# A change to a kernel

A Trainium2 kernel in raw Bass. Each change is traced through the code before it is run; then its result is given, and at the end why.

## The inputs

From the reference program:

~~~python
D_MODEL = 1024
BATCH = 1
SEQ = 512
DEPTH = 2
N_MIXERS = 2
N_HGRN_LAYERS = (DEPTH + 1) // 2
N_ATTN_LAYERS = DEPTH // 2
HGRN_EXPAND = 128
HGRN_HEADS = D_MODEL // HGRN_EXPAND
HGRN_KEY_DIM = HGRN_EXPAND
HGRN_VAL_DIM = D_MODEL // HGRN_HEADS
HGRN_QK_WIDTH = HGRN_HEADS * HGRN_KEY_DIM
HGRN_V_WIDTH = HGRN_HEADS * HGRN_VAL_DIM
HGRN_IN_WIDTH = 2 * HGRN_QK_WIDTH + 2 * HGRN_V_WIDTH
HGRN_CHUNK = 64
ATTN_HEAD_DIM = 128
DILATED_GROUPS = ((128, 1), (512, 4), (2048, 16))
HEADS_PER_GROUP = 4
N_GROUPS = len(DILATED_GROUPS)
ATTN_HEADS = HEADS_PER_GROUP * N_GROUPS
ATTN_WIDTH = ATTN_HEADS * ATTN_HEAD_DIM
ROPE_THETA = 10000.0
D_FF = ((8 * D_MODEL // 3 + 255) // 256) * 256
NORM_EPS = 1e-6
DEPTH_2 = 1
D_RNN = D_MODEL
RG_HEADS = 4
RG_BLOCK = D_RNN // RG_HEADS
RG_C = 8.0
CONV4_WIDTH = 4
D_CONV = D_MODEL
CONV3_WIDTH = 3
D_FF_2 = ((8 * D_MODEL + 3 * 256 - 1) // (3 * 256)) * 256
PLE_DIM = 256
EPS = 1e-6
W_IN = sum(IN_SPLITS)
_drawn_inputs = setup_inputs
def setup_inputs(seed=0):
    out = dict(first_inputs(seed))
    for name, value in second_inputs(seed + 1).items():
        if name != "x":
            out[name + "_2"] = value
    return out
def setup_inputs(seed=0):
    import zlib
    import numpy as np
    out = dict(_drawn_inputs(seed))
    spreads = {}
    factors = {'hgrn_out_norm': 3.08,
     'b_rg_r_2': 61.482,
     'b_rg_i_2': 32.893,
     'g_ple_2': 7.301,
     'norm_ffn': 3.586,
     'attn_w_qkv': 3.229,
     'attn_w_out': 3.226}
    for name, (base, spread) in spreads.items():
        noise = np.random.default_rng([zlib.crc32(name.encode()), seed]).standard_normal(out[name].shape)
        drawn = base * np.exp(spread * noise) if base else spread * noise
        out[name] = __import__('jax').numpy.asarray(drawn.astype(out[name].dtype))
    for name, factor in factors.items():
        out[name] = (out[name] * factor).astype(out[name].dtype)
    return out
~~~

## The kernel

This version passes the check below. Parts that the changes do not touch are left out, as marked.

~~~python
from contextlib import ExitStack
import itertools
import numpy as np
import concourse.bass as bass
from concourse import mybir
F32 = mybir.dt.float32
F32R = mybir.dt.float32r
U8 = mybir.dt.uint8
ALU = mybir.AluOpType
ACT = mybir.ActivationFunctionType
AX_X = mybir.AxisListType.X
P = 128
S = 512
DM = 1024
KC = DM // P
# ... lines 16 to 22 left out
PANEL = 2048
HALF = PANEL // KC
# ... lines 25 to 28 left out
ATT_SCALE = 128 ** -0.5
# ... lines 30 to 41 left out
def panel_plan():
    at, first = 0, {}
# ... lines 44 to 49 left out
        first[name] = at
        at += n
    first["end"] = at
    return first
def group_plan():
    at, first = 0, {}
    for name, n in (("f", 4), ("q", 4), ("i", 4), ("g", 4), ("hgrn_out", 4),
# ... lines 57 to 59 left out
                    ("rx", 4), ("cx", 8), ("rg", 8), ("bg", 8), ("yg", 8), ("rg_out", 4),
                    ("up2", FT), ("down2", 4), ("ple", 4), ("gate", 4)):
        first[name] = at
        at += n
    return first
# ... lines 65 to 71 stand in the diff
PAN = panel_plan()
GRP = group_plan()
PAIRS = HG // 2
STEPS = len(LEVELS) + 1
def mixer_order():
# ... lines 77 to 81 left out
MIX = mixer_order()
HOUT = len(MIX)
# ... lines 84 to 96 left out
        self.eng, self.sem, self.base, self.k, self.i, self.per = eng, sem, 0, 0, None, 0
# ... lines 98 to 104 left out
    def link(self, ins):
        self.step(ins)
        self.settle()
# ... lines 108 to 117 left out
def build(nc, wall, x_t, p_t, vecs_d, ident_d, cs_d, lmask_d, amask_d, sel_d, out_t):
    with ExitStack() as ctx:
# ... lines 120 to 122 left out
        def sem(name):
            return ctx.enter_context(nc.semaphore(name))
        h = sb("h", [P, KC, S])
        raw = sb("raw", [P, 2, PANEL])
        w_hi = sb("w_hi", [P, 2, PANEL], F32R)
        w_lo = sb("w_lo", [P, 2, PANEL], F32R)
# ... lines 129 to 131 left out
        ssq = sb("ssq", [P, S])
# ... lines 133 to 135 left out
        rstd = sb("rstd", [P, S])
        rcol = sb("rcol", [P, 2 * TT])
        ones_r = sb("ones_r", [P, P], F32R)
        ones = ones_r[:].bitcast(F32)
# ... lines 140 to 157 left out
        def place(name, where, unit, shape, dt=F32):
            return nc.alloc_sbuf_tensor_at(name, shape, dt, offset=region[where] + int(unit * UNIT))
        u_hi = place("u_hi", "u", 0, [P, KC, S], F32R)
        u_lo = place("u_lo", "u", KC, [P, KC, S], F32R)
# ... lines 162 to 171 left out
        gate = place("gate", "a", 36, [P, 4, S])
# ... lines 173 to 204 left out
        asq = place("asq", "a", 40, [P, 2, S])
        gel = place("gel", "a", 42, [P, 2, S])
        side = place("side", "a", 0, [P, KC, S])
        sgate = place("sgate", "a", 8, [P, KC, S])
# ... lines 209 to 214 stand in the diff
        MS = PB[4]
        def pair(g):
            return PB[2 * (g % 2)], PB[2 * (g % 2) + 1]
        def token_bank(n_th, t):
            return PB[6 + t] if n_th == 0 and t < 2 else PB[(2, 3, 6, 7)[t]] if n_th == 2 else PB[t]
# ... lines 220 to 225 left out
        out_stored = sem("out_stored")
        hi_ready = sem("hi_ready")
        lo_ready = sem("lo_ready")
        panel_done = sem("panel_done")
        group_free = sem("group_free")
# ... lines 231 to 235 left out
        h_ready = sem("h_ready")
        sq_ready = sem("sq_ready")
        sum_added = sem("sum_added")
# ... lines 239 to 243 left out
        rstd_ready = sem("rstd_ready")
        gains_joined = sem("gains_joined")
        first_loaded = [[sem(f"first_loaded{p}_{n}") for n in range(len(FIRST_PIECES))] for p in range(2)]
# ... lines 247 to 269 left out
        pin_ready = sem("pin_ready")
# ... lines 271 to 336 left out
        lam_exp = sem("lam_exp")
        lb_exp = sem("lb_exp")
        lb_in = sem("lb_in")
        pf_ready = sem("pf_ready")
# ... lines 341 to 351 stand in the diff
        def vec(first, j):
            return vecs[:, first + j:first + j + 1]
        def vec_i(first, i, step, s):
            return vecs[:, bass.ds(i * step + (first + s), 1)]
# ... lines 356 to 434 left out
        def lrow(g):
            return ssq[0:GH, :] if g == 2 else sq[0:GH, g, :]
# ... lines 437 to 444 left out
            return s_ab[hd % 2][:].rearrange("p n c -> p (n c)")[:, at:at + TT * CUT]
        def by_tile(t):
            return t.rearrange("p (r a) -> p r a", r=TT)
        def qk_banks(g, t):
# ... lines 449 to 460 stand in the diff
            return [PB[n] for n in ((0, 1), (2, 3), (6, 7), (4, 5))[t]]
        block = ctx.enter_context(nc.Block())
        @block.sync
        def _(sp):
            def load_panels(a, b):
                n = (b - a) // 2
                with sp.Fori(0, n) as i:
                    for s in range(2):
                        sp.wait_ge(lo_ready, i * 2 + (a + s - 1))
                        sp.dma_start(raw[:, (a + s) % 2, :], wall[i * 2 + (a + s)]).then_inc(raw_loaded[(a + s) % 2], 16)
                if (b - a) % 2:
                    sp.wait_ge(lo_ready, b - 2)
                    sp.dma_start(raw[:, (b - 1) % 2, :], wall[b - 1]).then_inc(raw_loaded[(b - 1) % 2], 16)
# ... lines 474 to 479 left out
            sp.dma_start(h[:, 0, :], x_v[:, 0, :]).then_inc(x0_loaded, 16)
            first_weights(0)
            sp.dma_start(h[:, 1, :], x_v[:, 1, :]).then_inc(x_loaded[0], 16)
            first_weights(1)
            for j in range(1, KC // 2):
                sp.dma_start(h[:, 2 * j:2 * j + 2, :], x_v[:, 2 * j:2 * j + 2, :]).then_inc(x_loaded[j], 16)
                first_weights(j + 1)
            for n in range(2, 4):
                sp.dma_start(raw[:, n % 2, :], wall[MIX[n]]).then_inc(raw_loaded[n % 2], 16)
            sp.dma_start(ident[:], ident_d).then_inc(const_loaded, 16)
            sp.dma_start(amask[:], amask_d).then_inc(const_loaded, 16)
            sp.dma_start(lmask_f[:], lmask_d).then_inc(const_loaded, 16)
            sp.wait_ge(consts_ready, 2)
            for a in (0, FAC_LO):
                sp.dma_start(sel[a:a + GH, :, :], sel_d).then_inc(const_loaded, 16)
            for n in range(4, HOUT):
                sp.wait_ge(lo_ready, n - 1)
                sp.dma_start(raw[:, n % 2, :], wall[MIX[n]]).then_inc(raw_loaded[n % 2], 16)
            load_panels(HOUT, PAN["a0"] + 2)
            sp.wait_ge(panel_done, PAN["a0"])
            sp.dma_start(cs[:], cs_d).then_inc(cs_loaded, 16)
            load_panels(PAN["a0"] + 2, PAN["attn_out"] + 2)
            sp.wait_ge(pv_done, GH)
            sp.wait_ge(qk_ready, 12)
            for n in range(TT):
                sp.wait_ge(v2_taken, n + 1)
                for b in range(TT if n < TT - 1 else 2):
                    sp.dma_start(av_moved[n][CUT * b:CUT * (b + 1), :], av[b::TT, 2, n, :])                        .then_inc(v_moved if n < TT - 1 else last_v_moved, 16)
            load_panels(PAN["attn_out"] + 2, PAN["down2"] + 4)
            sp.wait_ge(act_ready, 3 * FT)
            sp.dma_start(un[:], p_t.rearrange("(k p) s -> p k s", p=P)).then_inc(p_loaded, 16)
            load_panels(PAN["down2"] + 4, PAN["ple"])
            for p in range(PAN["ple"], PAN["end"]):
                at = PAN["end"] - 1 if p == PAN["ple"] else p - 1
# ... lines 514 to 527 stand in the diff
                q = p if i is None else i * 2 + p
                pool.wait_ge(hi_ready, q + 1)
                for k in range(PANEL // S):
                    c = slice(k * S, (k + 1) * S)
                    ins = nc.gpsimd.tensor_tensor(w_lo[:, s, c], raw[:, s, c], w_hi[:, s, c].bitcast(F32),
                                                  ALU.subtract)
                ins.then_inc(lo_ready, 1)
            def lo_panels(a, b):
                n = (b - a) // 2
                with pool.Fori(0, n) as i:
                    for s in range(2):
                        lo(a + s, (a + s) % 2, i)
                if (b - a) % 2:
                    lo(b - 1, (b - 1) % 2)
            def lo_piece(p, a, b):
                s = p % 2
                if a == 0:
                    pool.wait_ge(hi_ready, p + 1)
# ... lines 546 to 548 left out
                if b == 4:
                    ins.then_inc(lo_ready, 1)
            def out_pieces(p, a, b):
                s = p % 2
                if a == 0:
                    pool.wait_ge(hi_ready, p + 1)
# ... lines 555 to 558 left out
                if b == 4:
                    pool.wait_ge(out_lo, 4 * (p - HOUT) + 4)
                    pool.sem_inc(lo_ready, 1)
# ... lines 562 to 596 left out
            for p in range(PAIRS):
# ... lines 598 to 631 left out
                else:
                    for l in range(1, STEPS):
                        fold_keys(p, l)
                        if l == 3:
                            head_lower(2 * p - 2)
                        if l in (3, 4):
                            out_pieces(HOUT, 2 * l - 6, 2 * l - 4)
                        elif l == 6:
# ... lines 640 to 653 stand in the diff
            def af(out, in_, func, **k):
                return nc.scalar.activation(out, in_, func, **k)
            def conv(p, i=None, step=2):
                s = p % 2
                if i is None:
                    act.wait_ge(raw_loaded[s], 16 * (p // 2))
                    if p >= 4:
                        act.wait_ge(panel_done, p - 1)
                else:
                    act.wait_ge(raw_loaded[s], i * (8 * step) + 16 * (p // 2))
                    act.wait_ge(panel_done, i * step + (p - 1))
                af(w_hi[:, s, :], raw[:, s, :], ACT.Copy).then_inc(hi_ready, 1)
            def squares(m, j):
                if m == 7:
                    af(sq8[:, j, :], h[:, j, :], ACT.Square).then_inc(sq_ready, 1)
                    return
                for a in range(2 if m == TWIN else 1):
                    n = SQ0[m] + (2 * j + a if m == TWIN else j)
                    if n >= 2:
                        act.wait_ge(sum_added, n - 1)
                    k = {"scale": vec(GAIN[m], j)} if a else {}
                    af(sq[:, n % 2, :], h[:, j, :], ACT.Square, **k).then_inc(sq_ready, 1)
            def gain_of(m, j):
                return vec(GAIN[m] + (KC if m == TWIN else 0), j)
            def upper(m, j):
# ... lines 679 to 681 left out
                else:
                    act.wait_ge(h_ready, KC * (m - 1 if m <= TWIN else m) + j + 1)
                if m == TWIN and j == 0:
                    act.wait_ge(gains_joined, 1)
                af(u_hi[:, j, :], h[:, j, :], ACT.Copy, scale=gain_of(m, j)).then_inc(uhi_ready, 1)
            def upper_sums(m):
                for a in range(2 if m == TWIN else 1):
                    act.wait_ge(sum_added, SQ0[m] + (2 * KC - 1 + a if m == TWIN else KC))
                    af(sum_hi[a][:], (ssq2 if a else ssq)[:], ACT.Copy).then_inc(sum_upper, 1)
            def norm_scale(m):
                act.wait_ge(ms_ready, m + 1)
                if m == TWIN:
                    ch.link(af(rstd2[:], MS[:], ACT.Ln, bias=eps[:, 0:1], scale=1.0 / DM))
                    af(rstd2[:], rstd2[:], ACT.Exp, scale=-0.5).then_inc(r4_ready, 1)
                    act.wait_ge(t5_ready, 1)
                    ch.link(af(rstd[:], sq[:, 0, :], ACT.Ln, bias=eps[:, 0:1], scale=1.0 / DM))
                    af(rstd[:], rstd[:], ACT.Exp, scale=-0.5).then_inc(r5_ready, 1)
# ... lines 699 to 861 left out
            def exps(hd):
                act.wait_ge(max_ready, hd + 1)
                r = 4 * (hd % 2)
                for n in range(TT):
# ... lines 866 to 868 left out
                    if hd < GH and n:
                        ins = af(s_ab[1][:, n, :], s_ab[1][:, n, :], ACT.Exp, bias=cols[:, r + 1, n:n + 1],
                                 scale=ATT_SCALE, accum_out=cols[:, r + 3, n:n + 1])
# ... lines 872 to 994 left out
            for s in range(2):
                for q in range(4):
# ... lines 997 to 1000 left out
                    for c in range(2):
# ... lines 1002 to 1004 left out
                        else:
                            if j >= 2:
                                act.wait_ge(xi_ready, j - 1)
                            af(un[:, c, :], rg_banks(q)[c][:], ACT.Sigmoid, bias=vec(V_BI, j)).then_inc(ig_ready, 1)
                    if s == 0:
                        ins.then_inc(group_free, 1)
                    else:
                        act.wait_ge(ig_ready, 2 * q + 2)
                        act.sem_inc(group_free, 1)
# ... lines 1014 to 1020 left out
            for j in range(KC):
# ... lines 1022 to 1024 left out
                af(sq[:, s, :], rr[:, j, :], ACT.Tanh, scale=spl[:, 0, j:j + 1]).then_inc(decay_ready, 1)
                af(asq[:, s, :], rr[:, j, :], ACT.Exp, scale=spl[:, 5, j:j + 1]).then_inc(decay_ready, 1)
                af(rr[:, j, :], rr[:, j, :], ACT.Exp, scale=spl[:, 4, j:j + 1]).then_inc(decay_ready, 1)
                conv(PAN["bg"] + j + 2)
                act.wait_ge(bin_ready, j + 1)
                af(un[:, s, :], un[:, s, :], ACT.Tanh, scale=0.5).then_inc(sgc_ready, 1)
# ... lines 1031 to 1035 left out
            for j in range(KC):
                s = j % 2
                if j < KC - 1:
                    conv(PAN["yg"] + j + 2)
                act.wait_ge(yin_ready, 2 * j + 2)
                af(sq[:, s, :], sq[:, s, :], ACT.Gelu_apprx_tanh).then_inc(gel_ready, 1)
                af(un[:, s, :], un[:, s, :], ACT.Tanh, scale=0.5).then_inc(gel_ready, 1)
                if j == KC - 1:
                    conv(PAN["yg"] + j + 2)
                act.wait_ge(merged_ready, j + 1)
                af(m_hi[:, j, :], un[:, s, :], ACT.Copy, scale=0.5).then_inc(mhi_ready, 1)
            residual(PAN["rg_out"], 1, 5)
            ffn(2, 5)
            for q in range(4):
                if q < 3:
                    act.wait_ge(side_done, q + 1)
# ... lines 1052 to 1069 stand in the diff
                    af(sgate[:, j, :], sgate[:, j, :], ACT.Tanh, scale=0.5).then_inc(sgate_ready, 1)
# ... lines 1071 to 1107 stand in the diff
            tt, ts, stt = nc.vector.tensor_tensor, nc.vector.tensor_scalar, nc.vector.scalar_tensor_tensor
            cp = nc.vector.tensor_copy
            def lower(m, j):
                dve.wait_ge(uhi_ready, KC * m + j + 1)
                stt(u_lo[:, j, :], h[:, j, :], vec(GAIN[m] + (KC if m == TWIN else 0), j), u_hi[:, j, :].bitcast(F32),
                    ALU.mult, ALU.subtract).then_inc(u_ready, 1)
            def sums(m, j):
                for a in range(2 if m == TWIN else 1):
                    n = SQ0[m] + (2 * j + a if m == TWIN else j)
                    total = ssq2 if a else ssq
                    dve.wait_ge(sq_ready, n + 1)
                    if j == 0:
                        ins = cp(total[:], sq[:, n % 2, :])
                    else:
                        dve.wait_ge(sum_added, n)
                        ins = tt(total[:], total[:], sq[:, n % 2, :], ALU.add)
                    ins.then_inc(sum_added, 1)
            def residual(p0, g0, per, r, m):
                for q in range(4):
                    dve.wait_ge(panel_done, p0 + per * (q + 1))
                    for c in range(2):
                        j = 2 * q + c
                        tt(h[:, j, :], h[:, j, :], pair(g0 + q)[c][:], ALU.add).then_inc(h_ready, 1)
                    dve.wait_ge(h_ready, KC * r + 2 * q + 2)
                    dve.sem_inc(group_free, 1)
# ... lines 1133 to 1136 left out
                for a in range(2 if m == TWIN else 1):
                    dve.wait_ge(sum_upper, splits_before(m) + a + 1)
                    if m == TWIN:
                        dve.wait_ge(sum_added, SQ0[m] + 2 * KC)
                    tt(sum_lo[a][:], (ssq2 if a else ssq)[:], sum_hi[a][:].bitcast(F32), ALU.subtract)\
                        .then_inc(sum_split, 1)
            def scaled_pair(g, tiles, ready, before):
                for c in range(2):
                    tt(tiles[c], pair(g)[c][:], rstd[:], ALU.mult).then_inc(ready, 1)
                dve.wait_ge(ready, before + 2)
                dve.sem_inc(group_free, 1)
            def ffn(f, r, m):
                dve.wait_ge(rstd_ready, m + 1)
# ... lines 1150 to 1398 left out
            for p in range(TWO_LEVELS, PAIRS):
                for l in range(1, STEPS):
                    last = p == PAIRS - 1 and l == STEPS - 1
# ... lines 1402 to 1642 left out
            for j in range(KC):
                s, g = j % 2, GRP["bg"] + j
                dve.wait_ge(decay_ready, 3 * j + 3)
                stt(m2[:, j, :], asq[:, s, :], 1.0, sq[:, s, :], ALU.add, ALU.mult).then_inc(m2_ready, 1)
                dve.wait_ge(panel_done, PAN["bg"] + j + 1)
                tt(un[:, s, :], pair(g)[1][:], rstd[:], ALU.mult).then_inc(bin_ready, 1)
                tt(gel[:, s, :], pair(g)[0][:], rstd[:], ALU.mult).then_inc(group_free, 1)
                if j >= 4:
                    scan(j - 4)
                dve.wait_ge(group_free, g + 3)
# ... lines 1653 to 1655 left out
            for j in range(KC):
                s, g = j % 2, GRP["yg"] + j
                dve.wait_ge(panel_done, PAN["yg"] + j + 1)
                tt(sq[:, s, :], pair(g)[0][:], rstd[:], ALU.mult).then_inc(yin_ready, 1)
                tt(un[:, s, :], pair(g)[1][:], rstd[:], ALU.mult).then_inc(yin_ready, 1)
                dve.wait_ge(yin_ready, 2 * j + 2)
                dve.sem_inc(group_free, 1)
# ... lines 1663 to 1665 left out
                ch.link(stt(un[:, s, :], un[:, s, :], 1.0, sq[:, s, :], ALU.add, ALU.mult))
                ch.link(tt(un[:, s, :], un[:, s, :], rr[:, j, :], ALU.mult))
                tt(un[:, s, :], un[:, s, :], cc[:, j, :], ALU.add).then_inc(merged_ready, 1)
                dve.wait_ge(mhi_ready, j + 1)
                stt(m_lo[:, j, :], un[:, s, :], 0.5, m_hi[:, j, :].bitcast(F32), ALU.mult, ALU.subtract)\
                    .then_inc(mg_ready, 1)
            dve.wait_ge(h_ready, 5 * KC)
            residual(PAN["rg_out"], GRP["rg_out"], 1, 5, 5)
            ffn(2, 6, 5)
            def gated(j, n, cut):
                dve.wait_ge(sgate_ready, n + 1)
# ... lines 1677 to 1687 stand in the diff
                    tt(sgate[:, 2 * q + c, :], pair(g)[c][:], rstd[:], ALU.mult).then_inc(pin_ready, 1)
                dve.wait_ge(pin_ready, 2 * q + 2)
                if q == 0:
                    dve.wait_ge(group_free, GRP["gate"] + 2)
                dve.sem_inc(group_free, 1)
# ... lines 1693 to 1741 stand in the diff
                return nc.tensor.matmul(out, lhsT, rhs, start=start, stop=stop, skip_group_check=True)
            def at(c, i, step):
                return c if i is None else i * step + c
            def panel(p, g, x_hi, x_lo, i=None, pstep=2, gstep=2, ks=tuple(range(KC)), first=True, last=True,
                      inputs=None, m=None, banks=None, norm_at=None, late=False, beside=None, free=None):
                s, nk = p % 2, len(ks)
                banks = banks or pair(g)
                w = [t[:, s, :].rearrange("p (k c) -> p k c", c=HALF) for t in (w_hi, w_lo)]
                pe.wait_ge(hi_ready, at(p + 1, i, pstep))
                if first and free:
                    pe.wait_ge(*free)
                elif first:
                    pe.wait_ge(group_free, at(g + 1, i, gstep))
                if late:
                    ks, last_k, last = ks[:-1], ks[-1], False
                for n, k in enumerate(ks):
                    if m is not None and n == nk // 2 and norm_at is None:
                        norm(m)
                    if beside is not None:
                        beside(n)
                    if inputs is not None:
                        pe.wait_ge(inputs[0], inputs[1] + k + 1)
                    for c in range(2):
                        mm(banks[c][:], w[0][:, n, c * P:(c + 1) * P], x_hi[:, k, :], first and n == 0, False)
                        mm(banks[c][:], w[0][:, n, c * P:(c + 1) * P], x_lo[:, k, :], False, False)
                if norm_at is not None:
                    norm(m)
                if beside is not None:
                    beside(nk)
                pe.wait_ge(lo_ready, at(p + 1, i, pstep))
                for c in range(2):
                    for n, k in enumerate(ks):
                        ins = mm(banks[c][:], w[1][:, n, c * P:(c + 1) * P], x_hi[:, k, :], False,
                                 last and n == nk - 1)
                if late:
                    pe.wait_ge(inputs[0], inputs[1] + last_k + 1)
                    for c in range(2):
                        for a, (v, x) in enumerate(((w[0], x_hi), (w[0], x_lo), (w[1], x_hi))):
                            ins = mm(banks[c][:], v[:, nk - 1, c * P:(c + 1) * P], x[:, last_k, :], False, a == 2)
                ins.then_inc(panel_done, 1)
# ... lines 1782 to 1801 left out
            def project(name, n, x_hi, x_lo, m=None):
                first = 0
                if m is not None:
                    first = 2
# ... lines 1806 to 1822 left out
            def by_tokens(p0, g, n_th, tile_of, beside=None):
                for s in range(2):
                    p = p0 + s
                    w = [t[:, p % 2, :].rearrange("p (k c) -> p k c", c=S) for t in (w_hi, w_lo)]
                    pe.wait_ge(hi_ready, p + 1)
                    pe.wait_ge(lo_ready, p + 1)
                    for t in range(TT):
                        if s == 0 and t % 2 == 0 and n_th == 2:
                            pe.wait_ge(qk_ready, 2 + t // 2)
                        elif s == 0 and t % 2 == 0 and (n_th or t):
                            pe.wait_ge(group_free, g + t // 2 + 1)
# ... lines 1834 to 1844 left out
            def norm(m):
                if 0 < m < 7:
                    for a, bank in enumerate((MS, PB[5]) if m == TWIN else (MS,)):
                        pe.wait_ge(sum_split, splits_before(m) + a + 1)
                        mm(bank[:], ones_r[:], sum_hi[a][:], True, False)
                        ins = mm(bank[:], ones_r[:], sum_lo[a][:], False, True)
                else:
                    pe.wait_ge(sum_added, SQ0[m] + KC)
                    ins = mm(MS[:], ones[:], ssq[:])
                if m == 0:
                    for t in range(TT):
                        ins = mm(PB[5][:, t:t + 1], near(ssq, t), ones[:, 0:1])
                ins.then_inc(ms_ready, 1)
            def token_columns():
                pe.wait_ge(rstd_ready, 3)
                for k in range(2 * TT):
                    tile_of = (near, far)[k // TT]
                    ins = nc.tensor.transpose(PB[5][:, k * CUT:(k + 1) * CUT], tile_of(rstd[0:CUT, :], k % TT),
# ... lines 1863 to 1897 stand in the diff
                return t[:, n::TT]
            def ffn(f, m):
                project(f"up{f}", FT, u_hi, u_lo, m)
                residual(f"down{f}", act_hi, act_lo, (0, 8, 16, FT), (act_ready, FT * f))
            pe.sem_inc(group_free, 2)
            pe.wait_ge(consts_ready, 1)
            for n in range(WARM):
                ins = mm(near(PB[5], n % TT), ones[:], ones[:])
# ... lines 1906 to 1908 left out
            def k_step(n, k, x_hi, x_lo):
                w = [t[:, n % 2, :].rearrange("p (k c) -> p k c", c=HALF) for t in (w_hi, w_lo)]
                if k == 0:
                    if n < HOUT:
                        pe.wait_ge(lo_ready, n + 1)
                    pe.wait_ge(group_free, n + 1)
# ... lines 1915 to 1920 left out
            def out_step(n, k):
                pe.wait_ge(oh_ready, k + 1)
                pe.wait_ge(out_lo, 4 * (n - HOUT) + k // 2 + 1)
# ... lines 1924 to 2191 left out
            for s in range(2):
                p = PAN["rg"] + s
                w = [t[:, p % 2, :].rearrange("p (k c) -> p k c", c=HALF) for t in (w_hi, w_lo)]
                pe.wait_ge(lo_ready, p + 1)
                for q in range(4):
                    g = GRP["rg"] + 4 * s + q
                    pe.wait_ge(group_free, g - 1)
# ... lines 2199 to 2206 left out
            project("bg", KC, u_hi, u_lo)
            project("yg", KC, u_hi, u_lo)
            residual("rg_out", m_hi, m_lo, (0, KC), (mg_ready, 0), late=True)
            ffn(2, 5)
            p = PAN["ple"]
            w = [t[:, p % 2, :].rearrange("p (k c) -> p k c", c=DM) for t in (w_hi, w_lo)]
            pe.wait_ge(lo_ready, p + 1)
            pe.wait_ge(pf_ready, 1)
            for q in range(4):
                if q != 2:
# ... lines 2217 to 2235 stand in the diff
def _panel(w, ks, cols):
    t = np.asarray(w).reshape(-1, P, w.shape[-1])[list(ks)][:, :, cols]
    t = t.transpose(1, 0, 2).reshape(P, -1)
    return np.pad(t, ((0, 0), (0, PANEL - t.shape[1])))
def _panels(i):
    def cols(*starts):
        return np.concatenate([np.arange(c, c + P) for c in starts])
    def whole(w, first, n):
        return [_panel(w, range(KC), cols(first + 256 * k, first + 256 * k + P)) for k in range(n)]
    def paired(w, a, b, n):
        return [_panel(w, range(KC), cols(a + P * k, b + P * k)) for k in range(n)]
    def by_tokens(w, first, n):
        return [_panel(w, range(4 * s, 4 * s + 4), np.arange(first + S * k, first + S * (k + 1)))
                for k in range(n) for s in range(2)]
    def cut(w, cuts):
# ... lines 2251 to 2291 left out
    return np.eye(P, dtype=np.float32), cs.astype(np.float32), lmask, amask.astype(np.float32), sel
# ... lines 2293 to 2305 left out
    out = nc.dram_tensor("out_t", (DM, S), F32, kind="ExternalOutput").ap()
# ... lines 2307 to 2309 left out
~~~

## The check

Each version is built for the chip and then run in the instruction-level simulator with its race detector on. The run must end, and the outputs must be finite and agree with the reference within bounds. A version can fail by a data race, a semaphore race, a deadlock, NaN or inf, wrong values, a read of memory that it has not written, or a refusal by the build. The simulator fills memory that was never written with NaN and refuses most reads of bytes that still belong to an earlier tile.

## Change 1, to the kernel above

~~~diff
--- before.py
+++ after.py
@@ -65,7 +65,7 @@
 SQ0 = [KC * m for m in range(5)] + [KC * (m + 1) for m in range(5, 8)]
 GAIN = [V_NORM + KC * m for m in range(5)] + [V_NORM + KC * (m + 1) for m in range(5, 8)]
 TWIN = 4
-OUT_SPLIT = 6
+HALVED = 4
 WARM = 10
 def splits_before(m):
     return m - 1 + (m > TWIN)
@@ -209,6 +209,8 @@
         sq8 = place("sq8", "a", 16, [P, KC, S])
         sum_hi = [place(f"sum_hi{a}", where, 0, [P, S], F32R) for a, where in enumerate(("sq", "un"))]
         sum_lo = [place(f"sum_lo{a}", where, 1, [P, S], F32R) for a, where in enumerate(("sq", "un"))]
+        kept_hi = place("kept_hi", "a", 24, [P, 2, P], F32R)
+        kept_lo = place("kept_lo", "a", 25, [P, 2, P], F32R)
         p_hi = place("p_hi", "ssq2", 0, [P, 2, S], F32R)
         p_lo = place("p_lo", "un", 0, [P, 2, S], F32R)
         PB = [ctx.enter_context(nc.psum_tensor(f"bank{i}", [P, S], F32)) for i in range(8)]
@@ -341,11 +343,11 @@
         sgate_ready = sem("sgate_ready")
         gate_done = sem("gate_done")
         side_done = sem("side_done")
-        gained = sem("gained")
+        kept_upper = sem("kept_upper")
+        kept_lower = sem("kept_lower")
         last_part = sem("last_part")
-        rstd_out = sem("rstd_out")
+        late_side = sem("late_side")
         out_ready = sem("out_ready")
-        out_ready_pool = sem("out_ready_pool")
         def wait_apart(eng, s, value):
             eng.wait_ge(s, value)
             eng.sem_inc(waits_apart, 1)
@@ -449,12 +451,18 @@
             return (PB[6], PB[7]) if (g, t) == (0, 2) else (PB[0], PB[1]) if (g, t) == (0, 3) else pair(GRP[f"a{g}"] + t)
         def rg_banks(q):
             return [PB[n] for n in ((4, 5), (6, 7), (0, 1), (2, 3))[q]]
+        def side_weights(w):
+            return w[:, PAN["ple"] % 2, :].rearrange("p (k c) -> p k c", c=DM)
         def tokens(t):
             return slice(t * S // 2, (t + 1) * S // 2)
-        def part_bank(t, c):
-            return PB[5 + c] if t else pair(GRP["gate"] + 3)[c]
+        def part_bank(t, j):
+            if t and j < 6:
+                return PB[j + 1]
+            return pair(GRP["gate"] + (2 if t else j // 2))[j % 2]
         def sum_bank(t):
             return PB[7] if t else MS
+        def parts_before(t, j):
+            return HALVED * t + j
         def ple_banks(q):
             return (PB[5], PB[6]) if q == 2 else pair(GRP["ple"] + q)
         def rx_banks(t):
@@ -514,14 +522,10 @@
                 sp.wait_ge(lo_ready, p - 1)
                 sp.dma_start(raw[:, p % 2, :], wall[at]).then_inc(raw_loaded[p % 2], 16)
             out_v = out_t.rearrange("(k p) s -> p k s", p=P)
-            stores = ((0, 0, 2), (0, 2, 4), (0, 6, 8), (0, 4, 6), (1, 0, 2), (1, 2, 4), (1, 6, 8), (1, 4, 6))
-            for t, a, b in stores:
-                if a < OUT_SPLIT:
-                    sp.wait_ge(out_ready, OUT_SPLIT * t + b)
-                else:
-                    sp.wait_ge(out_ready_pool, (KC - OUT_SPLIT) * (t + 1))
+            for t, a, b in ((0, 0, 2), (0, 2, 4), (0, 4, 6), (0, 6, 8), (1, 0, 1), (1, 2, 4), (1, 6, 8)):
+                sp.wait_ge(out_ready, KC * t + b)
                 sp.dma_start(out_v[:, a:b, tokens(t)], h[:, a:b, tokens(t)]).then_inc(out_stored, 16)
-            sp.wait_ge(out_stored, 16 * len(stores))
+            sp.wait_ge(out_stored, 16 * 9)
         @block.gpsimd
         def _(pool):
             def lo(p, s, i=None):
@@ -640,14 +644,11 @@
                             out_pieces(HOUT + 1, 0, 1)
                             head_lower(2 * p - 1)
             out_pieces(HOUT + 1, 1, 4)
-            lo_panels(HOUT + 2, PAN["end"])
-            for t in range(2):
-                pool.wait_ge(gained, OUT_SPLIT + 2 * (t + 1))
-                pool.wait_ge(rstd_out, t + 1)
-                pool.wait_ge(h_ready, KC * 7 + 10)
-                for j in range(OUT_SPLIT, KC):
-                    x = h[:, j, tokens(t)]
-                    nc.gpsimd.tensor_tensor(x, x, rstd[:, tokens(t)], ALU.mult).then_inc(out_ready_pool, 1)
+            lo_panels(HOUT + 2, PAN["ple"] + 1)
+            pool.wait_ge(lo_ready, PAN["ple"] + 1)
+            nc.gpsimd.tensor_copy(kept_lo[:], side_weights(w_lo)[:, :, 7 * P:8 * P]).then_inc(kept_lower, 1)
+            pool.wait_ge(kept_lower, 1)
+            lo_panels(PAN["ple"] + 1, PAN["end"])
         @block.scalar
         def _(act):
             ch = Chain(act, act_chain)
@@ -1052,18 +1053,22 @@
                 else:
                     act.wait_ge(panel_done, PAN["ple"] + 1)
                 for c in range(2):
-                    ins = af(side[:, 2 * q + c, :], ple_banks(q)[c][:], ACT.Copy)
+                    cut = tokens(0) if (q, c) == (3, 1) else slice(0, S)
+                    ins = af(side[:, 2 * q + c, cut], ple_banks(q)[c][:, cut], ACT.Copy)
                     if q == 0 and c == 0:
                         act.wait_ge(group_free, GRP["ple"] + 2)
                 ins.then_inc(group_free, 1)
                 if q == 1:
                     upper_sums(6)
+                elif q == 2:
+                    act.wait_ge(hi_ready, PAN["ple"] + 1)
+                    af(kept_hi[:], side_weights(w_hi)[:, :, 7 * P:8 * P], ACT.Copy).then_inc(kept_upper, 1)
+                    act.wait_ge(kept_upper, 1)
             conv(PAN["gate"] + 1)
             norm_scale(6)
             nc.scalar.preload_act_table_set("exp_and_others")
-            for q in range(3):
-                if q < 2:
-                    conv(PAN["gate"] + q + 2)
+            for q in range(HALVED // 2):
+                conv(PAN["gate"] + q + 2)
                 for c in range(2):
                     j = 2 * q + c
                     act.wait_ge(pin_ready, j + 1)
@@ -1071,37 +1076,41 @@
                 for j in (2 * q, 2 * q + 1):
                     act.wait_ge(h_ready, KC * 7 + j + 1)
                     squares(7, j)
-            def part_gate(t, c):
-                act.wait_ge(pin_ready, 6 + 2 * t + c + 1)
-                x = sgate[:, 6 + c, tokens(t)]
+            def part_gate(t, j):
+                act.wait_ge(pin_ready, parts_before(t, j) + 1)
+                x = sgate[:, j, tokens(t)]
                 af(x, x, ACT.Tanh, scale=0.5).then_inc(sgate_ready, 1)
-            def part_square(t, c):
-                act.wait_ge(h_ready, KC * 7 + 6 + 2 * t + c + 1)
-                af(sq8[:, 6 + c, tokens(t)], h[:, 6 + c, tokens(t)], ACT.Square).then_inc(sq_ready, 1)
+            def part_square(t, j):
+                act.wait_ge(h_ready, KC * 7 + parts_before(t, j) + 1)
+                af(sq8[:, j, tokens(t)], h[:, j, tokens(t)], ACT.Square).then_inc(sq_ready, 1)
             def last_log(t):
                 act.wait_ge(ms_ready, 8 + t)
                 ch.link(af(rstd[:, tokens(t)], sum_bank(t)[:, tokens(t)], ACT.Ln, bias=eps[:, 0:1], scale=1.0 / DM))
             def last_factor(t):
                 af(sum_bank(t)[:, tokens(t)], rstd[:, tokens(t)], ACT.Exp, scale=-0.5).then_inc(rstd_ready, 1)
-            def last_factor_out(t):
-                act.wait_ge(rstd_ready, 8 + t)
-                af(rstd[:, tokens(t)], rstd[:, tokens(t)], ACT.Exp, scale=-0.5).then_inc(rstd_out, 1)
-            part_gate(0, 0)
-            part_gate(0, 1)
-            part_square(0, 0)
-            part_square(0, 1)
-            part_gate(1, 0)
+            for j in (4, 6):
+                part_gate(0, j)
+                part_gate(0, j + 1)
+                part_square(0, j)
+                part_square(0, j + 1)
+            part_gate(1, 4)
             nc.scalar.preload_act_table_set("natural_log_exp_and_others")
+            part_square(1, 4)
             last_log(0)
             last_factor(0)
-            part_square(1, 0)
             nc.scalar.preload_act_table_set("exp_and_others")
-            part_gate(1, 1)
-            last_factor_out(0)
+            part_gate(1, 5)
+            part_square(1, 5)
+            part_gate(1, 6)
+            part_square(1, 6)
+            part_gate(1, 7)
             nc.scalar.preload_act_table_set("natural_log_exp_and_others")
             last_log(1)
             last_factor(1)
-            last_factor_out(1)
+            for a, b in ((1, 2), (4, 6)):
+                act.wait_ge(out_ready, KC + b)
+                act.dma_start(out_t.rearrange("(k p) s -> p k s", p=P)[:, a:b, tokens(1)], h[:, a:b, tokens(1)])\
+                    .then_inc(out_stored, 16)
         @block.vector
         def _(dve):
             ch = Chain(dve, dve_chain)
@@ -1677,11 +1686,16 @@
                 x = sgate[:, j, cut]
                 ch.link(stt(x, x, 1.0, side[:, j, cut], ALU.add, ALU.mult))
                 stt(h[:, j, cut], x, 0.5, h[:, j, cut], ALU.mult, ALU.add).then_inc(h_ready, 1)
-            def last_gain(j, n, cut):
+            def last_sums(j, n, cut):
                 dve.wait_ge(sq_ready, SQ0[7] + n + 1)
-                ts(h[:, j, cut], h[:, j, cut], vec(GAIN[7], j), None, ALU.mult).then_inc(gained, 1)
+                if j == 0:
+                    ins = cp(ssq[:], sq8[:, j, :])
+                else:
+                    dve.wait_ge(sum_added, SQ0[7] + n)
+                    ins = tt(ssq[:, cut], ssq[:, cut], sq8[:, j, cut], ALU.add)
+                ins.then_inc(sum_added, 1)
             dve.wait_ge(rstd_ready, 7)
-            for q in range(3):
+            for q in range(HALVED // 2):
                 g = GRP["gate"] + q
                 dve.wait_ge(panel_done, PAN["gate"] + q + 1)
                 for c in range(2):
@@ -1693,49 +1707,53 @@
                 for j in (2 * q, 2 * q + 1):
                     gated(j, j, slice(0, S))
                 for j in (2 * q, 2 * q + 1):
-                    dve.wait_ge(sq_ready, SQ0[7] + j + 1)
-                    if j == 0:
-                        ins = cp(ssq[:], sq8[:, j, :])
-                    else:
-                        dve.wait_ge(sum_added, SQ0[7] + j)
-                        ins = tt(ssq[:], ssq[:], sq8[:, j, :], ALU.add)
-                    ins.then_inc(sum_added, 1)
-                    last_gain(j, j, slice(0, S))
-            def part_scaled(t, c):
-                dve.wait_ge(last_part, 2 * t + c + 1)
-                tt(sgate[:, 6 + c, tokens(t)], part_bank(t, c)[:, tokens(t)], rstd[:, tokens(t)], ALU.mult)\
+                    last_sums(j, j, slice(0, S))
+            def part_scaled(t, j):
+                dve.wait_ge(last_part, parts_before(t, j) - HALVED + 1)
+                tt(sgate[:, j, tokens(t)], part_bank(t, j)[:, tokens(t)], rstd[:, tokens(t)], ALU.mult)\
                     .then_inc(pin_ready, 1)
-            def part_gated(t, c):
-                gated(6 + c, 6 + 2 * t + c, tokens(t))
-            def part_gain(t, c):
-                last_gain(6 + c, 6 + 2 * t + c, tokens(t))
+            def part_gated(t, j):
+                gated(j, parts_before(t, j), tokens(t))
+            def part_sums(t, j):
+                last_sums(j, parts_before(t, j), tokens(t))
+            def late_gated():
+                dve.wait_ge(sgate_ready, parts_before(1, 7) + 1)
+                dve.wait_ge(late_side, 1)
+                x = sgate[:, 7, tokens(1)]
+                ch.link(stt(x, x, 1.0, part_bank(0, 7)[:, tokens(1)], ALU.add, ALU.mult))
+                stt(h[:, 7, tokens(1)], x, 0.5, h[:, 7, tokens(1)], ALU.mult, ALU.add).then_inc(h_ready, 1)
             def last_square():
-                dve.wait_ge(h_ready, KC * 7 + 10)
+                dve.wait_ge(h_ready, KC * 7 + parts_before(1, 7) + 1)
                 x = h[:, 7, tokens(1)]
                 tt(sq8[:, 7, tokens(1)], x, x, ALU.mult).then_inc(sq_ready, 1)
             def part_out(t, a, b):
-                dve.wait_ge(gained, 6)
                 dve.wait_ge(rstd_ready, 8 + t)
+                dve.wait_ge(sq_ready, SQ0[7] + parts_before(t, 7) + 1)
                 for j in range(a, b):
                     x = h[:, j, tokens(t)]
-                    tt(x, x, sum_bank(t)[:, tokens(t)], ALU.mult).then_inc(out_ready, 1)
-            part_scaled(0, 0)
-            part_scaled(0, 1)
-            part_gated(0, 0)
-            part_gated(0, 1)
-            part_scaled(1, 0)
-            part_gated(1, 0)
-            part_gain(0, 0)
-            part_gain(0, 1)
-            part_out(0, 0, 3)
-            part_scaled(1, 1)
-            part_out(0, 3, 4)
-            part_gated(1, 1)
+                    stt(x, x, vec(GAIN[7], j), sum_bank(t)[:, tokens(t)], ALU.mult, ALU.mult).then_inc(out_ready, 1)
+            for j in (4, 6):
+                part_scaled(0, j)
+                part_scaled(0, j + 1)
+                part_gated(0, j)
+                part_gated(0, j + 1)
+                part_sums(0, j)
+                part_sums(0, j + 1)
+            part_scaled(1, 4)
+            part_gated(1, 4)
+            part_sums(1, 4)
+            part_scaled(1, 5)
+            part_out(0, 0, 4)
+            part_gated(1, 5)
+            part_scaled(1, 6)
+            part_out(0, 4, 6)
+            part_gated(1, 6)
+            part_sums(1, 5)
+            part_out(0, 6, 8)
+            part_scaled(1, 7)
+            late_gated()
             last_square()
-            part_out(0, 4, OUT_SPLIT)
-            part_gain(1, 0)
-            part_gain(1, 1)
-            part_out(1, 0, OUT_SPLIT)
+            part_out(1, 0, 8)
         @block.tensor
         def _(pe):
             def mm(out, lhsT, rhs, start=True, stop=True):
@@ -1863,35 +1881,53 @@
                                               ident[0:CUT, 0:CUT])
                 ins.then_inc(columns_done, 1)
             def last_sum(t):
-                pe.wait_ge(sum_added, SQ0[7] + 6)
-                mm(sum_bank(t)[:, tokens(t)], ones[:], ssq[:, tokens(t)], True, False)
-                for c in range(2):
-                    pe.wait_ge(sq_ready, SQ0[7] + 6 + 2 * t + c + 1)
-                    ins = mm(sum_bank(t)[:, tokens(t)], ones[:], sq8[:, 6 + c, tokens(t)], False, c == 1)
+                left = (6, 7) if t else ()
+                pe.wait_ge(sum_added, SQ0[7] + (10 if t else 8))
+                ins = mm(sum_bank(t)[:, tokens(t)], ones[:], ssq[:, tokens(t)], True, not left)
+                for j in left:
+                    pe.wait_ge(sq_ready, SQ0[7] + parts_before(t, j) + 1)
+                    ins = mm(sum_bank(t)[:, tokens(t)], ones[:], sq8[:, j, tokens(t)], False, j == 7)
                 ins.then_inc(ms_ready, 1)
-            def last_gates(p, g):
-                w = [t[:, p % 2, :].rearrange("p (k c) -> p k c", c=HALF) for t in (w_hi, w_lo)]
-                def part(t, c, k, v, x, first, last):
-                    return mm(part_bank(t, c)[:, tokens(t)], v[:, k, c * P:(c + 1) * P], x[:, k, tokens(t)], first, last)
-                pe.wait_ge(hi_ready, p + 1)
-                pe.wait_ge(group_free, g + 1)
-                for c in range(2):
+            def last_gates():
+                def part(t, j, k, v, x, first, last):
+                    c, s = j % 2, (PAN["gate"] + j // 2) % 2
+                    w = v[:, s, :].rearrange("p (k c) -> p k c", c=HALF)
+                    return mm(part_bank(t, j)[:, tokens(t)], w[:, k, c * P:(c + 1) * P], x[:, k, tokens(t)], first, last)
+                def whole(t, j):
                     for k in range(KC):
-                        part(0, c, k, w[0], u_hi, k == 0, False)
-                        part(0, c, k, w[0], u_lo, False, False)
-                pe.wait_ge(lo_ready, p + 1)
-                for c in range(2):
+                        if (t, j, k) == (1, 5, 6):
+                            last_sum(0)
+                        part(t, j, k, w_hi, u_hi, k == 0, False)
+                        part(t, j, k, w_hi, u_lo, False, False)
+                        ins = part(t, j, k, w_lo, u_hi, False, k == KC - 1)
+                    ins.then_inc(last_part, 1)
+                pe.wait_ge(lo_ready, PAN["gate"] + 3)
+                pe.wait_ge(group_free, GRP["gate"] + 3)
+                whole(0, 4)
+                whole(0, 5)
+                pe.wait_ge(hi_ready, PAN["gate"] + 4)
+                pe.wait_ge(group_free, GRP["gate"] + 4)
+                for j in (6, 7):
                     for k in range(KC):
-                        ins = part(0, c, k, w[1], u_hi, False, k == KC - 1)
+                        part(0, j, k, w_hi, u_hi, k == 0, False)
+                        part(0, j, k, w_hi, u_lo, False, False)
+                pe.wait_ge(lo_ready, PAN["gate"] + 4)
+                for j in (6, 7):
+                    for k in range(KC):
+                        ins = part(0, j, k, w_lo, u_hi, False, k == KC - 1)
                     ins.then_inc(last_part, 1)
-                for c in range(2):
-                    for k in range(KC):
-                        part(1, c, k, w[0], u_hi, k == 0, False)
-                        part(1, c, k, w[0], u_lo, False, False)
-                        ins = part(1, c, k, w[1], u_hi, False, k == KC - 1)
-                    ins.then_inc(last_part, 1)
-                    if c == 0:
-                        last_sum(0)
+                whole(1, 4)
+                whole(1, 5)
+                pe.wait_ge(pin_ready, parts_before(0, 7) + 1)
+                whole(1, 6)
+                whole(1, 7)
+                pe.wait_ge(kept_upper, 1)
+                pe.wait_ge(kept_lower, 1)
+                for k in range(2):
+                    for a, (v, x) in enumerate(((kept_hi, p_hi), (kept_hi, p_lo), (kept_lo, p_hi))):
+                        ins = mm(part_bank(0, 7)[:, tokens(1)], v[:, k, :], x[:, k, tokens(1)], k == 0 and a == 0,
+                                 k == 1 and a == 2)
+                ins.then_inc(late_side, 1)
             def near(t, n):
                 return t[:, n * P:(n + 1) * P]
             def far(t, n):
@@ -2217,19 +2253,18 @@
                     pe.wait_ge(group_free, GRP["ple"] + q + 1)
                 for c in range(2):
                     j = 2 * q + c
+                    cut = tokens(0) if j == KC - 1 else slice(0, S)
                     for k in range(2):
                         for a, (v, x) in enumerate(((w[0], p_hi), (w[0], p_lo), (w[1], p_hi))):
-                            ins = mm(ple_banks(q)[c][:], v[:, k, j * P:(j + 1) * P], x[:, k, :],
+                            ins = mm(ple_banks(q)[c][:, cut], v[:, k, j * P:(j + 1) * P], x[:, k, cut],
                                      k == 0 and a == 0, k == 1 and a == 2)
                 ins.then_inc(side_done if q < 3 else panel_done, 1)
             norm(6)
             panel(PAN["gate"], GRP["gate"], u_hi, u_lo, inputs=(u_ready, KC * 6))
-            for q in range(1, 4):
-                if q < 3:
-                    panel(PAN["gate"] + q, GRP["gate"] + q, u_hi, u_lo)
-            last_gates(PAN["gate"] + 3, GRP["gate"] + 3)
-            for _ in range(9):
-                mm(part_bank(0, 0)[:, 0:P], ones[:], ones[:])
+            panel(PAN["gate"] + 1, GRP["gate"] + 1, u_hi, u_lo)
+            last_gates()
+            for _ in range(6):
+                mm(part_bank(0, 6)[:, 0:P], ones[:], ones[:])
             last_sum(1)
 def _tiles(v):
     return np.asarray(v).reshape(-1, P).T
~~~

### Trace

1. The hunks, in order.
- `OUT_SPLIT = 6` becomes `HALVED = 4`.
- New F32R tiles `kept_hi`, `kept_lo`, [128, 2, 128], units 24 and 25 of region "a".
- Semaphores: `gained`, `rstd_out`, `out_ready_pool` go; `kept_upper`, `kept_lower`, `late_side` come.
- Helpers `side_weights`, `part_bank(t, j)`, `parts_before(t, j) = 4t + j`.
- SP: seven stores on `out_ready`; final wait for `16 * 9`.
- Pool: output scaling removed; copy of `w_lo` into `kept_lo` between two `lo_panels`.
- ACT: `side[:, 7]` only for tokens 0; copy into `kept_hi`; gate loop of two trips; new part order; two stores.
- DVE: `last_sums`, `late_gated`, `part_out` with gain and all eight rows.
- PE: new `last_sum`, `last_gates`, late side matmuls, halved ple column 7, six dummy matmuls.

2. Banks. `group_plan` ends with ("ple", 4), ("gate", 4), so `GRP["gate"]` and `GRP["ple"]` share parity. Call A = `pair(GRP["gate"])`, B the other pair; both lie in PB0..3. `part_bank`: (0,4),(0,5) in A; (0,6),(0,7) in B; (1,4) PB5; (1,5) PB6; (1,6),(1,7) in A. `sum_bank` gives PB4 and PB7. The late side goes to B[1], tokens 1; the dummies to B[0].

3. Stores. For t=0 rows 0..7 wait for `out_ready` 2, 4, 6, 8. For t=1, SP takes rows 0, 2-3, 6-7 at 9, 12, 16; ACT takes rows 1 and 4-5 at 10 and 14. DVE alone increments, eight times for t=0 and eight for t=1, in row order. Seven plus two stores give 144, equal to `16 * 9`, and only the full total is waited for.

4. Counts. With base `KC * 7` = 56 and `SQ0[7]` = 64, the part index n runs 0..3 in the loop, 4..7 for t=0, 8..11 for t=1.
- `last_part`: PE order (0,4)..(0,7),(1,4)..(1,7) gives 1..8; `part_scaled` waits n − 3, the same numbers.
- `pin_ready`, `sgate_ready`, `h_ready`: each has one producer, in order of n, and the waits are n + 1.
- `sum_added`: 65..72, then (1,4) 73, (1,5) 74. `last_sum(0)` waits 72, `last_sum(1)` waits 74, then adds rows 6 and 7 from `sq8`. All eight rows enter both sums.

5. `sq_ready` has two producers: ACT gives 65..75, DVE's `last_square` gives 76. Can a wait be met by different increments? The waits above 72 are DVE for 73 and 74, PE for 75, PE and DVE for 76. The DVE increment follows `late_gated`, which has `dve.wait_ge(sgate_ready, parts_before(1, 7) + 1)`, 12. That increment comes from `part_gate(1, 7)`, placed after `part_square(1, 6)` on ACT. The Trainium skill, page "PSUM — Partial Sum Buffer", says the ScalarE queue is strict FIFO and that an increment attached to an engine instruction fires at its completion. So 75 is ACT's, and the chain through `sgate_ready` puts 76 behind it.

6. Deadlock? PE stops inside `whole(1, 5)` at k=6 for `sum_added` 72. DVE reaches `part_sums(0, 7)` with `last_part` ≤ 4 and ACT's `part_square(0, 7)`, none of which needs PE further. ACT's `last_log(0)` needs `ms_ready` 8, which follows. DVE's `part_out(0, 0, 4)` needs `rstd_ready` 8; ACT's `last_factor(0)` stands before `part_gate(1, 5)`. PE's `pin_ready` 8 comes from `part_scaled(0, 7)`. `late_side` needs only `kept_upper`, `kept_lower`. `last_log(1)` needs 74, 75, 76, all produced earlier in each stream. `group_free`: PE waits `GRP["gate"] + 3` and `+ 4`; the two loop trips raise it from +2 to +4. No cycle appears.

7. Overwrite of `rstd`. `last_log(0)` writes `rstd[:, tokens(0)]`; the last reader is `part_scaled(0, 7)`, before `part_sums(0, 7)` on DVE, which gates `ms_ready` 8. ACT also waited `pin_ready` 8 directly in `part_gate(0, 7)`. For tokens 1, `part_gate(1, 7)` waits `pin_ready` 12 ahead of `last_log(1)`. DVE's tokens-1 reads during `last_log(0)` touch other bytes.

8. PSUM conflicts, by bank.
- A at `whole(0, 4)`: `group_free` +3 follows the DVE's `pin_ready` 2 wait. DVE reads A[0] while PE writes A[1], a different bank.
- B at (0,6): `group_free` +4.
- A again at (1,6),(1,7): `pe.wait_ge(pin_ready, parts_before(0, 7) + 1)` covers the reads numbered 5 and 6.
- B[1] late side: the read (0,7) is number 8, covered by the same wait. `late_gated` reads after `late_side`; the dummies then write B[0], last read at number 7.
- PB5, PB6: ACT copied them at ple q=2; its `group_free` increment precedes the values PE has since waited for.
- PB4: `norm_scale(6)` read it before `rstd_ready` 7, which DVE waits before `sum_added` 72. `part_out` reads it after `rstd_ready` 8.

9. Written bits. `last_sum(0)` starts a group in PB4 while PB6's group is open; the Trainium skill, page "PSUM — Partial Sum Buffer", limits the clear to the bank of the output. The late side has `start` on `k == 0 and a == 0`, in a bank whose earlier group is closed and read. The dummies never touch B[1].

10. Unwritten reads? PE writes ple bank column 7 for tokens 0 only and ACT copies the same `cut`. `side[:, 7, tokens(1)]` stays unwritten; `part_gated(1, 7)` is never called, `late_gated` reads PSUM instead, as its single PSUM input. `sq8[:, 7, tokens(1)]` comes from `last_square`. `ssq` is fully written by the copy at j=0.

11. The kept tiles. Let p = `PAN["ple"]`. `side_weights` is [128, 2, 1024]; columns 896..1023 give [128, 2, 128], 1 KiB per partition. `sq8` fills units 16..23, so units 24 and 25 are clear of `side`, `sgate`, `sq8`.
- Pool: `pool.wait_ge(lo_ready, p + 1)` orders the copy after its own subtract; `pool.wait_ge(kept_lower, 1)` holds `lo(p + 2)`, which rewrites the slot.
- ACT: waits `hi_ready` p + 1, copies, waits `kept_upper`; the slot is rewritten by `conv(PAN["gate"] + 1)` after the loop, `PAN["gate"]` being p + 1 by the slot arithmetic, though that plan line is left out.
- Both copies are F32R to F32R in SBUF; ACT and Pool already write F32R tiles (`w_hi`, `w_lo`). The builder's treatment of an F32R input without `bitcast` is not printed, and the Trainium skill does not say.

12. Do earlier tenants of units 24, 25 still have readers? The placements in lines 162 to 171 and 173 to 204 are left out. Pool's copy follows `hi_ready` p + 1; by `conv`, that needs `panel_done` p − 1, so only the last down2 panel (p − 1) may still run on PE. That panel reads `act_hi`, `act_lo`, whose units are not printed. If what that panel reads includes unit 25, Pool's write is unordered against PE's reads. ACT's copy is later, behind `side_done` 3, and closed. For Pool the printed lines show neither overlap nor disjointness.

13. `p_hi`, `p_lo` live in "ssq2" and "un" and are now read late. `upper_sums(6)` uses a=0 only, in "sq"; `norm_scale(6)` is not the twin. No printed line writes those regions before the late matmuls.

14. `h` before scaling. `part_out(0, ·)` waits `sq_ready` 72, after ACT's squares of all tokens-0 rows; `part_out(1, ·)` waits 76. The gain now multiplies after the squares, the same product as before.

15. Weighing. Every printed count matches, no cycle forms, every bank reuse has a closing wait. The riskiest new access is Pool's write of `kept_lo`: `pool.wait_ge(kept_lower, 1)` and `pe.wait_ge(kept_lower, 1)` close it on the printed side, while the earlier tenant is unseen. No printed line shows a fault, so the version is expected to pass, with a data race there as the main residual risk.

Verdict before the run: it passes the check (chance of passing: 62 in 100).

### Result

The version passed the check. It also gave the right result on a Trainium2 chip.

## Why change 1 passed

A near version failed with a data race:

~~~text
PsumBankConflict: PSUM bank conflict (core 0): PE WRITE(bank6) and the earlier DVE READ(bank6) both use PSUM bank 6, partitions 0-31, and nothing orders them: the earlier instruction is DVE instruction #1195 and engine PE is only synchronized with DVE instructions through #1190.
Prior Instruction I-4231 : DVE TensorTensor wait:S[last_part]>=6 out=[dt.float32@sgate_107_set+2816:[[4096, 128], [1, 256]]] in=[dt.float32@bank6_set+256:[[512, 128], [1, 256]], dt.float32@rstd_set+256:[[512, 128], [1, 256]]] op=AluOpType.mult  update:S[pin_ready]++1
[cut]
~~~

From that version to this one:

~~~diff
--- before.py
+++ after.py
@@ -457,7 +457,7 @@
             return slice(t * S // 2, (t + 1) * S // 2)
         def part_bank(t, j):
-            if t == 0:
-                return pair(GRP["gate"] + j // 2)[j % 2]
-            return PB[j + 1] if j < 6 else PB[(2, 0)[j - 6]]
+            if t and j < 6:
+                return PB[j + 1]
+            return pair(GRP["gate"] + (2 if t else j // 2))[j % 2]
         def sum_bank(t):
             return PB[7] if t else MS
@@ -2265,5 +2265,5 @@
             last_gates()
             for _ in range(6):
-                mm(part_bank(1, 5)[:, 0:P], ones[:], ones[:])
+                mm(part_bank(0, 6)[:, 0:P], ones[:], ones[:])
             last_sum(1)
 def _tiles(v):
~~~

The weak place is PSUM bank reuse at the end of PE's stream, where every late write needs a wait that covers the last DVE read of its bank.

The rule comes from the message and from the Trainium skill, page "PSUM — Partial Sum Buffer": two engines on one bank and quadrant must be ordered, even at different columns.

The near version aimed the six dummy matmuls at `part_bank(1, 5)[:, 0:P]`, which is PB[6]. The message's earlier instruction waits `last_part>=6` and reads bank6 from column 256: that is `part_scaled(1, 5)`, since 9 − 4 + 1 = 6, and it raises `pin_ready` to 10. The PE instruction is cut from the message; after `whole(1, 5)` the only PE writes to PB[6] are the dummies, at columns 0..127, so it is one of them. The only printed PE wait on `pin_ready`, `pe.wait_ge(pin_ready, parts_before(0, 7) + 1)`, is for 8. The wait of `last_sum(0)` for `sum_added` 72 reaches only `part_sums(0, 7)`, five DVE instructions before that read, as #1190 and #1195 in the message show; `last_sum(1)` with its `sum_added` wait comes after the dummies.

This version writes `mm(part_bank(0, 6)[:, 0:P], ones[:], ones[:])`. That bank's last read is `part_scaled(0, 6)`, increment 7, which the wait for 8 covers. The same wait covers reads 5 and 6 before (1,6) and (1,7) reuse that pair, and read 8 before the late side.

No chip run of the near version is shown. The skill page reports `PSUM_COLLISION` for such an overlap.

The trace in hindsight. The forecast was right. Step 8 decided it: it placed the dummies in B[0], "last read at number 7", under the wait for `pin_ready` 8, the line the near version's target escaped. 

Step 11 rested on left-out lines for `PAN["gate"]` = p + 1 and left open the F32R input without `bitcast`; the build accepted both copies. Step 12 rested on unprinted placements of `act_hi`, `act_lo`; the race detector reported nothing for `kept_lo`. Step 13 covered printed writers only. Step 15 ranked `kept_lo` as the riskiest access, whereas the near version's run points to the bank of the dummy matmuls.

To carry over. When a change reassigns PSUM banks among late matmul groups, list every PE write, dummy matmuls included, and check that PE has waited for a semaphore value that covers the last DVE and ACT accesses, reads and writes, to that bank and quadrant, directly or through a chain of other engines' waits; disjoint columns do not excuse the wait.
